# A change to a kernel

A Trainium2 kernel in raw Bass. Each change is traced through the code before it is run; then its result is given, and at the end why.

## The inputs

From the reference program:

~~~python
D_MODEL = 1024
BATCH = 1
SEQ = 256
DEPTH = 2
GRID_W = 64
CTX_LEN = 256
EPS = 1e-6
ROPE_THETA = 10000.0
Q_BLOCK = 128
FOURIER_WIDTH = D_MODEL // 4
FOURIER_GROUPS = 4
FOURIER_GROUP_DIM = FOURIER_WIDTH // FOURIER_GROUPS
DIFF_WIDTH = D_MODEL - FOURIER_WIDTH
DIFF_HEAD_DIM = 64
DIFF_V_DIM = 2 * DIFF_HEAD_DIM
DIFF_HEADS = DIFF_WIDTH // DIFF_V_DIM
IN_WIDTH_EVEN = 3 * DIFF_WIDTH + FOURIER_WIDTH
ATTN_SCALE = DIFF_HEAD_DIM ** -0.5
LAMBDA_STD = 0.1
CONV_WIDTH = 31
D_FF = -(-8 * D_MODEL // (3 * 256)) * 256
HEAD_DIM = 64
CONV_CH = 256
CONV_WIDTH_2 = 3
HGRN_HEADS = 4
HGRN_DK = 64
HGRN_DV = 64
HGRN_QK = HGRN_HEADS * HGRN_DK
HGRN_WIDTH = HGRN_HEADS * HGRN_DV
CHUNK = 64
FOX_HEADS = 8
FOX_WIDTH = FOX_HEADS * HEAD_DIM
MIX_WIDTH = CONV_CH + HGRN_WIDTH + FOX_WIDTH
MIX_IN_SIZES = (CONV_CH, CONV_CH, CONV_CH,
                HGRN_QK, HGRN_QK, HGRN_WIDTH, HGRN_WIDTH,
                FOX_WIDTH, FOX_WIDTH, FOX_WIDTH, FOX_HEADS)
D_FF_2 = 2816
def setup_inputs(seed=0):
    out = dict(first_inputs(seed))
    for name, value in second_inputs(seed + 1).items():
        if name != "x":
            out[name + "_2"] = value
    return out
def setup_inputs(seed=0):
    import zlib
    import numpy as np
    out = dict(_drawn_inputs(seed))
    spreads = {}
    factors = {'ev_lambda_q2': 8.0,
     'od_pw1_b': 6.774,
     'od_dw_b': 3.988,
     'od_ln_b': 5.133,
     'od_pw2_b': 3.319,
     'ffn1_norm_2': 3.728,
     'hgrn_out_gain_2': 7.802,
     'fox_q_gain_2': 8.0,
     'fox_k_gain_2': 8.0,
     'ffn2_norm_2': 5.632}
    for name, (base, spread) in spreads.items():
        noise = np.random.default_rng([zlib.crc32(name.encode()), seed]).standard_normal(out[name].shape)
        drawn = base * np.exp(spread * noise) if base else spread * noise
        out[name] = __import__('jax').numpy.asarray(drawn.astype(out[name].dtype))
    for name, factor in factors.items():
        out[name] = (out[name] * factor).astype(out[name].dtype)
    return out
~~~

## The kernel

This version passes the check below. Parts that the changes do not touch are left out, as marked.

~~~python
from contextlib import ExitStack
import numpy as np
import concourse.bass as bass
from concourse import mybir
F32 = mybir.dt.float32
F32R = mybir.dt.float32r
U8 = mybir.dt.uint8
ALU = mybir.AluOpType
ACT = mybir.ActivationFunctionType
AX = mybir.AxisListType
P = 128
D = 1024
KD = D // P
T = 2
# ... lines 15 to 17 left out
NC = KF // 2
HALF = 256
CH = 2 * HALF
SLAB = 2048
RING = 4
# ... lines 23 to 25 left out
GRID_W, ROPE_THETA, HD = 64, 10000.0, 64
# ... lines 27 to 31 left out
PERIOD = 160
FREQ = PERIOD // 2 + 1
# ... lines 34 to 73 left out
    def up(self, name, key=0, step=1):
        assert (name, key) not in self.table, (name, key)
        shared = SEMAPHORE.get(name, name)
        self.n[shared] = self.n.get(shared, 0) + step
        self.table[name, key] = self.n[shared]
        return self.sem(name), step
    def at(self, name, key=0):
        return self.sem(name), 1 if self.known is None else self.known[name, key]
# ... lines 82 to 84 left out
    slabs, first, dense = [], {}, []
# ... lines 86 to 94 left out
    def add(parts, split=True):
# ... lines 96 to 113 left out
        first[name] = len(dense)
# ... lines 115 to 130 left out
        first[name] = len(dense)
# ... lines 132 to 138 left out
    for half in range(2):
# ... lines 140 to 144 left out
        for half in range(2):
# ... lines 146 to 149 left out
        for half in range(2):
            in_slab(c, half)
    ada(0, 4, 0)
    for half in range(2):
# ... lines 154 to 198 left out
DOWNS = [(4, 0), (NC, 1), (4, 0), (NC, 1), (NC, None), (4, None), (NC, None), (NC, None), (4, None), (NC, None)]
# ... lines 200 to 213 left out
def program(nc, A, out, known):
    ctx = ExitStack()
    with ctx:
        counts = Counts(nc, ctx, known)
        up, at = counts.up, counts.at
# ... lines 219 to 227 left out
        hi = [place(f"hi{r}", [P, SLAB], F32R) for r in range(RING)]
        lo = [place(f"lo{r}", [P, SLAB], F32R) for r in range(RING)]
        X = place("X", [P, T, D])
        scr_at = used_bytes[0]
        XTh = place("XTh", [P, KD, S], F32R)
        XTl = place("XTl", [P, KD, S], F32R)
# ... lines 234 to 243 left out
        COLS = place("COLS", [P, A["cols"].shape[1]])
# ... lines 245 to 261 left out
        bank = [ctx.enter_context(nc.psum_tensor(f"bank{b}", [P, 512], F32)) for b in range(8)]
        acc = [[bank[4 + 2 * t + n] for n in range(2)] for t in range(T)]
        tok = [slice(t * P, (t + 1) * P) for t in range(T)]
# ... lines 265 to 287 left out
        UR = tile_at("UR", [P, T, D], ht_at + 8192)
# ... lines 289 to 295 left out
        FWD = tile_at("FWD", [P, T, T, 2, FREQ], cst_at)
# ... lines 297 to 338 left out
        slabs, first, dense = weight_slabs(A)
# ... lines 340 to 352 left out
        def tensor_engine(pe):
            def ready(d):
                pe.wait_ge(*at("hi", d))
                pe.wait_ge(*at("lo", d))
                return d % RING
            def three(dst, xh, xl, wh, wl, start, stop):
                pe.matmul(dst, xh, wh, start=start, stop=False)
                pe.matmul(dst, xh, wl, start=False, stop=False)
                return pe.matmul(dst, xl, wh, start=False, stop=stop)
            def half_chunk(d, half, groups, signal=True, between=None):
                r = ready(d)
                for k in range(4):
                    if between is not None and k == 2:
                        between()
                    kk = 4 * half + k
# ... lines 368 to 370 left out
                if signal:
                    last.then_inc(*up("used", d))
# ... lines 373 to 391 left out
            def half_gate(l, mod, h, b):
                pe.wait_ge(*at("ones"))
                pe.wait_ge(*at("ada_part", (l, mod, h, KD - 1)))
                pe.matmul(b[:, :], ONES[:, :], ROW[:, h * 512:(h + 1) * 512], start=True,
                          stop=True).then_inc(*up("gate_sum", (l, mod, h)))
            def half_turn(l, mod, h, b):
# ... lines 398 to 405 left out
                pe.wait_ge(*at("ada_part", (l, mod, h, KD - 1)))
# ... lines 407 to 417 left out
            def turn_half(mod, h):
                pe.wait_ge(*at("row", (0, mod, h)))
                for k in range(4):
                    kk = 4 * h + k
# ... lines 422 to 424 left out
            pe.wait_ge(*at("cs"))
# ... lines 426 to 450 left out
            def diff_scores(u):
# ... lines 452 to 454 left out
                for c in range(2):
                    cs = slice(c * HD, (c + 1) * HD)
# ... lines 457 to 584 left out
            def fourier_rows(t):
                r = ready(first["down0"])
                for n in range(2):
                    kk = 2 * DOWN0[0] + n
                    sh, sl = XTh[:, kk, tok[t]], XTl[:, kk, tok[t]]
                    w = [(hi[r][:, n * D + m * 512:n * D + m * 512 + 512], lo[r][:, n * D + m * 512:n * D + m * 512 + 512])
# ... lines 591 to 621 left out
            fourier_rows(1).then_inc(*up("used", first["down0"]))
            def normed_first(p):
                return p in SHIFTED or p == 3
            def turn(p, t):
# ... lines 626 to 628 left out
                elif p == 3:
# ... lines 630 to 638 left out
            def down(p, xh, xl, late, order=None, before=None, after=None):
                nslab, d = DOWNS[p][0], first[f"down{p}"]
                order = order or range(nslab)
                def products(s, t):
                    r = (d + s) % RING
                    for n in range(2):
                        kk = 2 * order[s] + n
                        sh, sl = xh[:, kk, tok[t]], xl[:, kk, tok[t]]
                        w = [(hi[r][:, n * D + m * 512:n * D + m * 512 + 512], lo[r][:, n * D + m * 512:n * D + m * 512 + 512])
# ... lines 648 to 655 left out
                for s in range(1 if p == 0 else 0, nslab - 3):
                    ready(d + s)
# ... lines 658 to 660 left out
                    products(s, 1).then_inc(*up("used", d + s))
# ... lines 662 to 665 left out
                for s in range(nslab - 3, nslab):
                    ready(d + s)
# ... lines 668 to 673 left out
                products(nslab - 3, 1).then_inc(*up("used", d + nslab - 3))
                if p < 9 and not normed_first(p):
                    turn(p, 0)
                products(nslab - 2, 1).then_inc(*up("used", d + nslab - 2))
                if normed_first(p):
                    turn(p, 0)
                products(nslab - 1, 1).then_inc(*up("used", d + nslab - 1))
            def first_chunk(p):
                d = first[f"up{p}"]
                def products(half, t):
                    r = (d + half) % RING
                    for k in range(4):
                        kk = 4 * half + k
                        last = three(bank[t][:, :], XTh[:, kk, tok[t]], XTl[:, kk, tok[t]],
                                     hi[r][:, k * CH:(k + 1) * CH], lo[r][:, k * CH:(k + 1) * CH], kk == 0, kk == KD - 1)
                    return last
                ready(d)
# ... lines 691 to 694 left out
                ready(d + 1)
# ... lines 696 to 698 left out
                products(0, 1).then_inc(*up("used", d))
                products(1, 1).then_inc(*up("used", d + 1))
            def first_chunks(p, between, after):
                d = first[f"up{p}"]
                def products(c, half, t):
                    r = (d + 2 * c + half) % RING
                    for k in range(4):
                        kk = 4 * half + k
                        last = three(bank[2 * c + t][:, :], XTh[:, kk, tok[t]], XTl[:, kk, tok[t]],
                                     hi[r][:, k * CH:(k + 1) * CH], lo[r][:, k * CH:(k + 1) * CH], kk == 0, kk == KD - 1)
# ... lines 709 to 711 left out
                for c in range(2):
                    for half in range(2):
                        ready(d + 2 * c + half)
                        products(c, half, 0)
                        if (c, half) == (1, 0):
# ... lines 717 to 720 left out
                for c in range(2):
                    products(c, 0, 1).then_inc(*up("used", d + 2 * c))
                    if c:
                        between()
                    products(c, 1, 1).then_inc(*up("used", d + 2 * c + 1))
            def x_groups(c):
                return [(bank[2 * (c % 2) + t], XTh, XTl, t) for t in range(T)]
# ... lines 728 to 764 left out
                        half_turn(l, mod, h, bank[1])
                if p in SHIFTED:
                    pe.wait_ge(*at("gate_full", (*FFN_GATE[p], 1)))
                if p == 0:
                    pe.wait_ge(*at("mods", (1, 1, 0, "full")))
                down(p + 1, HTh, HTl, late, after=ada_in_down if p == 0 else None)
            def before_w_out(s):
                pe.wait_ge(*at("o_hi", DOWN0[s]))
                pe.wait_ge(*at("o_lo", DOWN0[s]))
            def last_pair():
                pe.wait_ge(*at("diff_out", N - 1))
# ... lines 776 to 789 stand in the diff
                pe.wait_ge(*at("conv_in", 3))
                if c:
                    pe.wait_ge(*at("conv_row", (c - 1, 1)))
                pe.matmul(bank[6][:, :], INV[0:FREQ + 1, 0, :], ZR[0:FREQ + 1, c, :, :].rearrange("p o n -> p (o n)"),
                          start=True, stop=False)
                pe.wait_ge(*at("conv_zi", c))
                pe.matmul(bank[6][:, :], INV[0:FREQ, 1, :], ZI[c % 2][0:FREQ, :, :].rearrange("p o n -> p (o n)"),
                          start=False, stop=True).then_inc(*up("conv_rows", c))
            d = first["up1"]
            def taps():
                pe.wait_ge(*at("tap_in", 4))
                for cs in range(2):
                    for q in range(4):
                        rows = slice(32 * q, 32 * q + TAPS)
                        last = pe.matmul(bank[4 + q][0:FREQ, cs * HALF:(cs + 1) * HALF], TAPD[rows, cs, :], TAPW[rows, :],
                                         start=True, stop=True, tile_position=(32 * q, 0))
                last.then_inc(*up("tap_freq"))
            first_chunks(1, taps, lambda: None)
            for c in range(1, 4):
                if c == 1:
                    pe.wait_ge(*at("tap_row", 3))
# ... lines 811 to 822 stand in the diff
                for k in (2 * i, 2 * i + 1):
                    for t in range(T):
                        pe.wait_ge(*at("ln_normed", t))
                        last = pe.transpose(bank[i][:, (k % 2) * S + t * P:(k % 2) * S + (t + 1) * P],
                                            CV[:, t, k * P:(k + 1) * P], IDENT[:, :])
                last.then_inc(*up("ln_turned", i))
            def before_pw2(s):
                pe.wait_ge(*at("ln_hi", s))
                pe.wait_ge(*at("ln_lo", s))
            def gate_here():
                pe.wait_ge(*at("ln_silu", 1))
                for h in range(2):
                    half_gate(1, 2, h, bank[h])
            pe.wait_ge(*at("conv_row", (3, 1)))
            pe.wait_ge(*at("mods", (1, 4, 1, "full")))
            down(2, XTh, XTl, gate_here, before=before_pw2)
# ... lines 839 to 855 left out
            def hgrn_products(l, i, lhs, rhs, b):
                for h in range(HG_H):
                    for t in range(T):
                        part = slice((h % 2) * HD, (h % 2 + 1) * HD)
                        o = (2 * t + h // 2) * P
                        last = pe.matmul(bank[b + h % 2][:, o:o + P], lhs[part, h // 2, tok[t]],
                                         rhs[part, h // 2, tok[t]], start=True, stop=True)
                last.then_inc(*up("hg_prod", (l, i)))
            def hgrn_cross(l, b):
                for h in range(HG_H):
                    part = slice((h % 2) * HD, (h % 2 + 1) * HD)
                    o = h // 2 * P
                    last = pe.matmul(bank[b + h % 2][:, o:o + P], K1[part, h // 2, tok[0]], Q1[part, h // 2, tok[1]],
# ... lines 869 to 901 left out
            def fox_scores(l, i):
                b0 = 2 if i % 2 else 4
                places = [(t, (t + 1) * P, 0 if t else 2 * P) for t in (1, 0)]
                for t, n, o in places:
                    for x in range(2):
                        part = slice(64 * x, 64 * x + HD)
                        pe.matmul(bank[b0 + x][:, o:o + n], QKT[part, i, tok[t]], QKT[part, 4 + i, 0:n], start=(t == 1), stop=False)
# ... lines 909 to 911 left out
                for t, n, o in places:
                    for x in range(2):
                        rows, one = slice(64 * x, 64 * x + 64), 2 * i + x
# ... lines 915 to 924 left out
            def fox_values(l, i):
                for x in range(2):
# ... lines 927 to 930 left out
                    v = [UM[:, kt, c:c + HD] for kt in range(T)]
# ... lines 932 to 941 left out
            def mix(p):
# ... lines 943 to 945 left out
                for t in range(T):
                    for k in range(KD):
                        last = pe.matmul(bank[7][:, t * FOX_H:(t + 1) * FOX_H], FULL[:, k, tok[t]], WF[:, k, :],
                                         start=(k == 0), stop=(k == KD - 1))
                last.then_inc(*up("fox_z", l))
                for s in range(2, 12):
# ... lines 952 to 960 left out
                    elif s == 4:
# ... lines 962 to 965 left out
                    elif s == 6:
                        pe.wait_ge(*at("fox_c", l))
                        hgrn_level(l, 1)
                    elif s >= 7:
# ... lines 970 to 975 left out
                    elif s == 10:
# ... lines 977 to 990 left out
                r = ready(d + 12)
                def gate_columns(t):
                    for k in range(KD):
                        wh, wl = hi[r][:, k * HALF:(k + 1) * HALF], lo[r][:, k * HALF:(k + 1) * HALF]
                        last = three(bank[t][:, 0:HALF], XTh[:, k, tok[t]], XTl[:, k, tok[t]], wh, wl, k == 0, k == KD - 1)
# ... lines 996 to 1003 left out
                gate_columns(1).then_inc(*up("used", d + 12))
                e, sums = first[f"down{p + 1}"], sums_of(p + 1)
                def result(s, t, parts=(0, 1)):
                    q = ready(e + s)
                    pe.wait_ge(*at("y_hi", (l, s)))
                    pe.wait_ge(*at("y_lo", (l, s)))
                    for n in parts:
                        kk = 2 * s + n
                        sh, sl = XTh[:, kk, tok[t]], XTl[:, kk, tok[t]]
                        w = [(hi[q][:, n * D + m * 512:n * D + m * 512 + 512], lo[q][:, n * D + m * 512:n * D + m * 512 + 512])
# ... lines 1014 to 1044 left out
                result(0, 1).then_inc(*up("used", e))
# ... lines 1046 to 1052 left out
                result(1, 1, (1,)).then_inc(*up("used", e + 1))
                result(2, 1).then_inc(*up("used", e + 2))
                turn(p + 1, 0)
                result(3, 1).then_inc(*up("used", e + 3))
# ... lines 1057 to 1060 left out
        def scalar_engine(act):
            def split(d):
                if d >= len(dense):
                    return
                g, r = dense[d], d % RING
                act.wait_ge(*at(f"landed{g % RAW}", (g, 1)))
                if d >= RING:
                    act.wait_ge(*at("used", d - RING))
                act.activation(hi[r][:, :], raw[g % RAW][:, :], ACT.Copy).then_inc(*up("hi", d))
            def ada_row(h, b):
                act.wait_ge(*at("ada_turned", (0, 3, h)))
                act.wait_ge(*at("ada_used", (0, 4, 2 * h + 1)))
                act.activation(ROW[0:98, h * CH:(h + 1) * CH], b[0:98, :], ACT.Copy).then_inc(*up("row", (0, 4, h)))
            def bias_rows(l, mod):
                act.dma_start(GATE[:, int(mod == 5), :],
                              A["ada_b"][l, mod * D:(mod + 1) * D].partition_broadcast(P)).then_inc(*up(f"bias{mod}", l, 16))
# ... lines 1077 to 1079 left out
            act.dma_start(COLS[:, :], A["cols"]).then_inc(*up("cols_in", 0, 16))
# ... lines 1081 to 1085 left out
            act.activation(CS[:, :, 0:2], col("c", 2 * KD).rearrange("p (c k) -> p k c", c=2), ACT.Silu).then_inc(*up("cs"))
            junk = FULL[:, 0:4, :].rearrange("p k s -> p (k s)")
            def squares(n, src, loaded):
                act.wait_ge(*at(loaded))
                for t in range(T):
# ... lines 1091 to 1093 left out
                    act.activation(ST[:, o:o + 1], ST[:, o:o + 1], ACT.Sqrt, scale=1.0 / D,
                                   bias=col("eps", 1)).then_inc(*up("std_in", (n, t)))
# ... lines 1096 to 1118 left out
            def from_x(c):
                a, b2 = COLS5[c]
                b = bank[2] if c == 1 else bank[0]
                act.wait_ge(*(at("used", d + 2 * c + 1) if c < 2 else at("x_pass", c)))
                if c == 1:
                    act.activation(UROW[:, 0, a:a + HALF], b[:, 0:HALF], ACT.Copy)
                    last = act.activation(UROW[:, 0, b2:b2 + HALF], b[:, HALF:CH], ACT.Copy)
                else:
                    last = act.activation(UROW[:, 0, a:a + CH], b[:, :], ACT.Copy)
                last.then_inc(*up("uc_act", (c, "x")))
            def from_ctx(c):
                o = COLS5[c][0] - DW
                act.wait_ge(*at("used", d + 2 * c + 1))
                act.activation(CROW[:, 0, o:o + CH], bank[2][:, :], ACT.Copy).then_inc(*up("uc_act", (c, "c")))
# ... lines 1133 to 1174 left out
            def diff_softmax(u):
# ... lines 1176 to 1180 left out
                for c, pb in ((0, P0[j]), (1, P1[j])):
                    act.activation(pb[:, :], bank[scored[j][c]][:, :], ACT.Exp, bias=st[:, c:c + 1],
# ... lines 1183 to 1197 left out
            def pair_norm(i, n):
                ss = SS[:, :, 2 * i:2 * i + 2 * n]
                act.wait_ge(*at("diff_sq", 4 * (i + n) - 1))
                act.activation(ss, ss, ACT.Sqrt, scale=1.0 / VD, bias=col("eps", 1)).then_inc(*up("diff_std", i))
            def four(step):
# ... lines 1203 to 1206 left out
                elif step == 2:
                    act.wait_ge(*at("four_c"))
                    act.activation(ZT[:, :, :], b[:, :].rearrange("p (m s) -> p m s", m=2), ACT.Copy).then_inc(*up("four_z"))
            def o_high(i):
                k = 2 * (i % 2)
                high("o_hi", i, XTh[:, 2 * i:2 * i + 2, :], OT[:, k:k + 2, :], at("o_full", i))
# ... lines 1213 to 1242 left out
            def rows(p, t):
# ... lines 1244 to 1249 left out
                act.activation(st, st, ACT.Sqrt, scale=1.0 / D, bias=col("eps", 1)).then_inc(*up("std", (p, t)))
            def turn(p, t):
                for h in range(2):
                    ks = slice(4 * h, 4 * h + 4)
                    high("xt_hi", (p, t, h), XTh[:, ks, tok[t]], FULL[:, ks, tok[t]], at("full", (p, t, h)))
            def down(p, late, after=None):
# ... lines 1256 to 1258 left out
                for s in range(nslab - 3):
                    if late is not None and s == 0:
                        late()
                    split(d + s + RING)
# ... lines 1263 to 1267 left out
                split(d + nslab - 3 + RING)
                split(d + nslab - 2 + RING)
                if two_first(p):
                    split(d + nslab - 1 + RING)
                rows(p, 1)
            def first_chunk(p):
                d = first[f"up{p}"]
                turn(p, 1)
                if not two_first(p):
                    split(d - 1 + RING)
                if p not in SHIFTED:
# ... lines 1279 to 1282 left out
                    act.activation(ST[:, 0:T], ST[:, 0:T], ACT.Sqrt, scale=1.0 / D, bias=col("eps", 1)).then_inc(*up("std2", p))
                if p in FFNS:
                    table(ACT.Silu, (p, "silu"))
                split(d + RING)
            def ffn(p):
# ... lines 1288 to 1292 left out
                for c in range(NC):
                    if c == 0:
# ... lines 1295 to 1301 left out
                        elif p == 2:
                            act.wait_ge(*at("added", (1, 1)))
                            bias_rows(1, 5)
                    else:
                        split(d + 2 * c + RING)
                        turn_chunk(c - 1, bank[4])
                    act.wait_ge(*at("used", d + 2 * c + 1))
# ... lines 1309 to 1311 left out
                    split(d + 2 * c + 1 + RING)
# ... lines 1313 to 1319 left out
            ffn(0)
            def conv_row(c, t):
                act.wait_ge(*at("conv_rows", c))
                act.activation(CV[:, t, c * HALF:(c + 1) * HALF], bank[6][:, t * HALF:(t + 1) * HALF], ACT.Copy,
                               accum_out=LN[:, t, c:c + 1]).then_inc(*up("conv_row", (c, t)))
            d = first["up1"]
            for c in range(4):
                if c == 0:
                    first_chunk(1)
                    act.wait_ge(*at("tap_freq"))
                    for q in range(4):
# ... lines 1331 to 1337 stand in the diff
                            conv_row(c - 2, t)
# ... lines 1339 to 1344 stand in the diff
                conv_row(2, t)
            for t in range(T):
                conv_row(3, t)
            junk2 = FULL[:, 0:4, :].rearrange("p k s -> p (k s)")
            for t in range(T):
                act.wait_ge(*at("ln_mean", t))
                if t:
                    act.wait_ge(*at("ln_sq", 0))
                act.activation(junk2, CV[:, t, :], ACT.Square, bias=LN[:, t, 5:6],
                               accum_out=LN[:, t, 6:7]).then_inc(*up("ln_sq", t))
                act.wait_ge(*at("ln_sq", t))
                act.activation(LN[:, t, 7:8], LN[:, t, 6:7], ACT.Sqrt, scale=1.0 / D,
                               bias=col("eps", 1)).then_inc(*up("ln_std", t))
            table(ACT.Silu, "ln_silu")
            for i in range(4):
                act.wait_ge(*at("ln_turned", i))
                for k in (2 * i, 2 * i + 1):
                    last = act.activation(FULL[:, k, :], bank[i][:, (k % 2) * S:(k % 2 + 1) * S], ACT.Silu,
                                          scale=col("od_ln_g")[:, k:k + 1], bias=col("od_ln_b")[:, k:k + 1])
                last.then_inc(*up("ln_silu", i))
                high("ln_hi", i, XTh[:, 2 * i:2 * i + 2, :], FULL[:, 2 * i:2 * i + 2, :], at("ln_silu", i))
# ... lines 1366 to 1381 left out
            def fox_softmax(l, i):
                b0 = 2 if i % 2 else 4
                act.wait_ge(*at("fox_low", (l, i)))
                for x in range(2):
                    if i >= 2:
                        act.wait_ge(*at("fox_pturned", (l, i - 2, x)))
                    for t in (1, 0):
                        n, o = (t + 1) * P, 0 if t else 2 * P
                        last = act.activation(FP[i % 2][x][:, o:o + n], bank[b0 + x][:, o:o + n], ACT.Exp,
                                              bias=fox_stat(i, 3 * x + (0 if t else 2), 1), accum_out=fox_stat(i, 6 + 2 * x + t, 1))
# ... lines 1392 to 1407 left out
            def mix(p):
                l, d = MIXES[p], first[f"up{p}"]
                def rows_of(c):
                    act.wait_ge(*at("used", d + 2 * c + 1))
# ... lines 1412 to 1475 left out
                act.wait_ge(*at("used", d + 12))
# ... lines 1477 to 1480 left out
                high("y_hi", (l, 0), XTh[:, 0:2, :], CBT[:, :, :], at("c3_out", l))
# ... lines 1482 to 1495 left out
                high("y_hi", (l, 1), XTh[:, 2:4, :], bank[4][:, :].rearrange("p (k s) -> p k s", k=2), at("y_turned", (l, 1)))
# ... lines 1497 to 1501 left out
                high("y_hi", (l, 2), XTh[:, 4:6, :], bank[2][:, :].rearrange("p (k s) -> p k s", k=2), at("y_turned", (l, 2)))
                split(d + 16)
                fox_values(l, 3)
                high("y_hi", (l, 3), XTh[:, 6:8, :], bank[3][:, :].rearrange("p (k s) -> p k s", k=2), at("y_turned", (l, 3)))
# ... lines 1506 to 1513 left out
        def vector_engine(dve):
            def split(d):
                if d >= len(dense):
                    return
                g, r = dense[d], d % RING
                dve.wait_ge(*at(f"landed{g % RAW}", (g, 1)))
                if d >= RING:
                    dve.wait_ge(*at("used", d - RING))
                dve.wait_ge(*at("hi", d))
                dve.tensor_tensor(lo[r][:, :], raw[g % RAW][:, :], hi[r][:, :].bitcast(F32), ALU.subtract).then_inc(*up("lo", d))
            def ada_mods(l, mod, b):
                n = (0, 1, None, 2, 3)[mod]
                sums = b[:, 0:2 * KD].rearrange("p (k c) -> p k c", c=2)
                o = vec[f"ada_b{l}"] + mod * KD
                bias = COLS[:, o:o + KD]
                dve.wait_ge(*at("ada_turned", (l, mod)))
                dve.tensor_tensor(MODS[:, l, n, :], sums[:, :, 0], bias, ALU.add).then_inc(*up("mods", (l, n, 0)))
# ... lines 1531 to 1535 left out
            def ada_quarter(l, mod, s):
                g, h = first["ada", l, mod, s], s // 2
                w = raw[g % RAW][:, :].rearrange("p (k n) -> p k n", k=4)
                part = ROW[:, h * CH:(h + 1) * CH]
                dve.wait_ge(*at(f"landed{g % RAW}", (g, 1)))
                if s % 2 == 0:
# ... lines 1542 to 1544 left out
                    elif mod == 5 and l == 0:
# ... lines 1546 to 1549 left out
                for k in range(4):
                    kk = 4 * (s % 2) + k
                    if kk == 0:
                        m = dve.tensor_scalar(part, w[:, k, :], CS[:, kk, 0:1], None, ALU.mult)
                    else:
                        dve.wait_ge(*at("ada_part", (l, mod, h, kk - 1)))
                        m = dve.scalar_tensor_tensor(out=part, in0=w[:, k, :], scalar=CS[:, kk, 0:1], in1=part, op0=ALU.mult,
                                                     op1=ALU.add)
                    m.then_inc(*up("ada_part", (l, mod, h, kk)))
            def half_mods(l, mod, h, b):
# ... lines 1560 to 1562 left out
                bias = COLS[:, o + 4 * h:o + 4 * h + 4]
                dve.wait_ge(*at("ada_turned", (l, mod, h)))
                if n % 2 == 0:
                    dve.tensor_tensor(MODS[:, l, n, ks], sums[:, ks, 0], bias, ALU.add).then_inc(*up("mods", (l, mod, h, "full")))
                    return
                gain = col(f"mix{l}" if n == 1 else f"ffn{l}")
                dve.tensor_tensor(MODS[:, l, n, ks], sums[:, ks, 0], bias, ALU.add).then_inc(*up("mods", (l, mod, h, "sum")))
# ... lines 1570 to 1572 left out
            def half_gate(l, mod, h, b):
                part = GATE[:, int(mod == 5), h * 512:(h + 1) * 512]
                dve.wait_ge(*at(f"bias{mod}", l))
                dve.wait_ge(*at("gate_sum", (l, mod, h)))
                dve.tensor_tensor(part, b[:, :], part, ALU.add).then_inc(*up("gate_full", (l, mod, h)))
            def first_mods(mod, h):
# ... lines 1579 to 1581 left out
                bias = COLS[:, o + 4 * h:o + 4 * h + 4]
                dve.wait_ge(*at("ada_turned", (0, mod, h)))
                dve.tensor_tensor(MODC[:, mod, ks], sums[:, ks, 1], bias, ALU.add).then_inc(*up("modc", (mod, name)))
                dve.tensor_tensor(MODS[:, 0, mod, ks], sums[:, ks, 0], bias, ALU.add).then_inc(*up("mods", (0, mod, name, 0)))
# ... lines 1586 to 1633 left out
            def from_x(c):
                a, b2 = COLS5[c]
                b = bank[3] if c == 1 else bank[1]
                dve.wait_ge(*(at("used", d + 2 * c + 1) if c < 2 else at("x_pass", c)))
# ... lines 1638 to 1643 left out
            def from_ctx(c):
                o = COLS5[c][0] - DW
                dve.wait_ge(*at("used", d + 2 * c + 1))
                dve.tensor_copy(CROW[:, 1, o:o + CH], bank[3][:, :]).then_inc(*up("uc_dve", (c, "c")))
# ... lines 1648 to 1758 left out
            def o_low(i):
                k = 2 * (i % 2)
                ks = slice(2 * i, 2 * i + 2)
                low("o_lo", i, XTl[:, ks, :], OT[:, k:k + 2, :], XTh[:, ks, :], at("o_hi", i))
# ... lines 1763 to 1793 left out
            def residual(p, t):
# ... lines 1795 to 1799 left out
                else:
                    dve.wait_ge(*at("used", first[f"down{p}"] + DOWNS[p][0] - 1))
                for n in range(2):
                    cols = slice(n * 512, n * 512 + 512)
                    src = sums_of(p)[t][n][:, :]
                    if gate is None:
                        half = 0.5 if DOWNS[p][0] == NC else 1.0
                        last = dve.scalar_tensor_tensor(out=X[:, t, cols], in0=src, scalar=half, in1=X[:, t, cols],
                                                        op0=ALU.mult, op1=ALU.add)
                    else:
                        if p == 2:
                            dve.tensor_tensor(XN[:, t, cols], src, B2[:, cols], ALU.add).then_inc(*up("down_bias", (t, n)))
                            dve.wait_ge(*at("down_bias", (t, n)))
                            src = XN[:, t, cols]
                        last = dve.tensor_tensor(XN[:, t, cols], src, GATE[:, gate, cols], ALU.mult)
# ... lines 1815 to 1819 left out
            def rows(p, t):
                residual(p, t)
                if t == 1 and two_first(p):
                    split(first[f"up{p}"] - 1 + RING)
# ... lines 1824 to 1834 left out
            def turn(p, t):
                for h in range(2):
                    b = turn_bank(p, t, h)
                    ks = slice(4 * h, 4 * h + 4)
                    dve.wait_ge(*at("turned", (p, t, h)))
                    if p in SHIFTED:
                        l, n = SHIFTED[p]
                        for k in range(4):
                            kk = 4 * h + k
                            last = dve.tensor_scalar(FULL[:, kk, tok[t]], b[:, k * P:(k + 1) * P], MODS[:, l, n + 1, kk:kk + 1],
                                                     MODS[:, l, n, kk:kk + 1], ALU.mult, ALU.add)
                    else:
                        last = dve.tensor_tensor(FULL[:, ks, tok[t]], b[:, :].rearrange("p (k s) -> p k s", k=4),
                                                 col(GAINS[p])[:, ks].unsqueeze(2).broadcast_to([P, 4, P]), ALU.mult)
                    last.then_inc(*up("full", (p, t, h)))
                for h in range(2):
                    ks = slice(4 * h, 4 * h + 4)
                    low("xt_lo", (p, t, h), XTl[:, ks, tok[t]], FULL[:, ks, tok[t]], XTh[:, ks, tok[t]],
                        at("xt_hi", (p, t, h)))
            def down(p, late, after=None):
                nslab, d = DOWNS[p][0], first[f"down{p}"]
                for s in range(nslab - 3):
                    if late is not None and s == 0:
                        late()
                    split(d + s + RING)
# ... lines 1860 to 1864 left out
                if p - 1 in MIXES:
                    rows(p, 1)
                    split(d + nslab - 3 + RING)
                else:
                    split(d + nslab - 3 + RING)
                    split(d + nslab - 2 + RING)
                    rows(p, 1)
            def first_chunk(p):
                d = first[f"up{p}"]
                turn(p, 1)
                if p - 1 in MIXES:
                    split(d - 2 + RING)
                if not two_first(p):
                    split(d - 1 + RING)
# ... lines 1879 to 1881 left out
                split(d + RING)
            def ffn(p, during=None):
# ... lines 1884 to 1893 left out
                for c in range(NC):
# ... lines 1895 to 1898 left out
                    else:
                        split(d + 2 * c + RING)
# ... lines 1901 to 1903 left out
                    for t in range(T):
                        b = bank[2 * (c % 2) + t]
                        dve.wait_ge(*at("gated_ffn", (f, c, t)))
                        if p in SHIFTED:
                            last = dve.tensor_tensor(HID[:, t, :], SG[:, t, :], b[:, HALF:CH], ALU.mult)
                        else:
                            last = dve.scalar_tensor_tensor(out=HID[:, t, :], in0=b[:, HALF:CH], scalar=ST[:, t:t + 1],
                                                            in1=SG[:, t, :], op0=ALU.mult, op1=ALU.mult)
                        last.then_inc(*up("hidden", (f, c, t)))
                    split(d + 2 * c + 1 + RING)
# ... lines 1914 to 1928 left out
            def multiply(c):
                cos, sin = (bank[4 + n][0:FREQ, :].rearrange("p (o n) -> p o n", o=T) for n in range(2))
                wc, ws = (WH[0:FREQ, n, c * HALF:(c + 1) * HALF].unsqueeze(1).broadcast_to([FREQ, T, HALF]) for n in range(2))
                zr, zi, p0, p1 = ZR[0:FREQ, c, :, :], ZI[c % 2][0:FREQ, :, :], ZP[0][0:FREQ, :, :], ZP[1][0:FREQ, :, :]
                dve.wait_ge(*at("tap_row", 3))
                dve.wait_ge(*at("conv_freq", c))
                if c >= 1:
                    dve.wait_ge(*at("conv_zi", c - 1))
                if c >= 2:
                    dve.wait_ge(*at("conv_rows", c - 2))
                dve.tensor_tensor(zr, cos, wc, ALU.mult)
                dve.tensor_tensor(p0, sin, ws, ALU.mult).then_inc(*up("conv_part", (c, 0)))
                dve.wait_ge(*at("conv_part", (c, 0)))
                dve.tensor_tensor(zr, zr, p0, ALU.add).then_inc(*up("conv_zr", c))
                dve.tensor_tensor(zi, sin, wc, ALU.mult)
                dve.tensor_tensor(p1, cos, ws, ALU.mult).then_inc(*up("conv_part", (c, 1)))
                dve.wait_ge(*at("conv_part", (c, 1)))
                dve.tensor_tensor(zi, zi, p1, ALU.subtract).then_inc(*up("conv_zi", c))
            d = first["up1"]
            for c in range(4):
# ... lines 1949 to 1969 stand in the diff
                    ada_quarter(*unit)
            multiply(3)
            split(d + 7 + RING)
            for t in range(T):
                dve.wait_ge(*at("conv_row", (3, t)))
                dve.tensor_reduce(LN[:, t, 4:5], LN[:, t, 0:4], AX.X, ALU.add).then_inc(*up("ln_sum", t))
                dve.wait_ge(*at("ln_sum", t))
                dve.tensor_scalar(LN[:, t, 5:6], LN[:, t, 4:5], -1.0 / D, None, ALU.mult).then_inc(*up("ln_mean", t))
            for t in range(T):
                dve.wait_ge(*at("ln_std", t))
# ... lines 1980 to 1984 left out
            for i in range(4):
                low("ln_lo", i, XTl[:, 2 * i:2 * i + 2, :], FULL[:, 2 * i:2 * i + 2, :], XTh[:, 2 * i:2 * i + 2, :],
# ... lines 1987 to 2095 left out
            def hgrn_heads(l, step):
# ... lines 2097 to 2105 left out
                elif step == 1:
# ... lines 2107 to 2116 left out
            def mix(p):
                l, d = MIXES[p], first[f"up{p}"]
                qk = UM[:, :, o_fq:o_fv]
                def rows_of(c):
                    dve.wait_ge(*at("used", d + 2 * c + 1))
# ... lines 2122 to 2174 left out
                for o in (32, 96):
                    rows = slice(o, o + 32)
# ... lines 2177 to 2266 left out
        def gpsimd_engine(pool):
            pool.memset(CS[:, :, :], 0.0).then_inc(*up("cs_zero"))
            pool.memset(ONES[:, :], 1.0).then_inc(*up("ones"))
            pool.wait_ge(*at("used", first["w_in"] + 9))
# ... lines 2271 to 2280 left out
            pool.dma_start(FWD[:, :, :, :, :], A["forward"]).then_inc(*up("conv_const", 0, 16))
            pool.dma_start(INV[:, :, :], A["inverse"]).then_inc(*up("conv_const", 1, 16))
# ... lines 2283 to 2287 left out
            pool.dma_start(ZR[FREQ:FREQ + 1, :, :, :], A["conv_bias"]).then_inc(*up("conv_in", 3, 16))
# ... lines 2289 to 2322 left out
        def sync_engine(sp):
            for g, (_, parts) in enumerate(slabs):
                r = g % RAW
                if g >= RAW:
# ... lines 2327 to 2333 left out
                    else:
                        sp.wait_ge(*at("hi", freed))
                        sp.wait_ge(*at("lo", freed))
                for n, (dst, src) in enumerate(parts(raw[r])):
                    sp.dma_start(dst, src).then_inc(*up(f"landed{r}", (g, n), 16))
            for t in range(T):
                sp.wait_ge(*at("added", (9, t)))
                sp.dma_start(out[0, tok[t], :], X[:, t, :]).then_inc(*up("stored", t, 16))
# ... lines 2342 to 2348 left out
def constants():
# ... lines 2350 to 2363 left out
    for kt in range(T):
# ... lines 2365 to 2393 left out
    row = np.repeat(np.arange(rows, dtype=np.float32), GRID_W)
    colm = np.tile(np.arange(GRID_W, dtype=np.float32), rows)
    half = HD // 2
# ... lines 2397 to 2407 left out
def columns(inputs):
# ... lines 2409 to 2430 left out
    bias = np.asarray(inputs["od_dw_b"])[0].reshape(1, 4, 1, HALF)
# ... lines 2432 to 2451 left out
~~~

## The check

Each version is built for the chip and then run in the instruction-level simulator with its race detector on. The run must end, and the outputs must be finite and agree with the reference within bounds. A version can fail by a data race, a semaphore race, a deadlock, NaN or inf, wrong values, a read of memory that it has not written, or a refusal by the build. The simulator fills memory that was never written with NaN and refuses most reads of bytes that still belong to an earlier tile.

## Change 1, to the kernel above

~~~diff
--- before.py
+++ after.py
@@ -776,14 +776,31 @@
                 turn_pair(2, bank[3])
             down(0, XTh, XTl, last_pair, DOWN0, before_w_out)
             ffn(0)
-            def forward(c):
+            def forward(c, kts=(0, 1)):
                 pe.wait_ge(*at("conv_const", 1))
-                for o in range(T):
-                    for kt in range(T):
-                        pe.wait_ge(*at("gated", (c, kt)))
-                        for cs in range(2):
-                            last = pe.matmul(bank[4 + cs][0:FREQ, o * HALF:(o + 1) * HALF], FWD[:, kt, o, cs, :],
-                                             UR[:, kt, c * HALF:(c + 1) * HALF], start=(kt == 0), stop=(kt == T - 1))
+                cols = slice(c * HALF, (c + 1) * HALF)
+                def tile(t):
+                    for cs in range(2):
+                        pe.matmul(bank[4 + cs][0:FREQ, t * HALF:(t + 1) * HALF], FWD[:, t, t, cs, :], UR[:, t, cols],
+                                  start=(t == 0), stop=False)
+                def edges(first):
+                    for kt, cs in ((1, first), (0, 1 - first)):
+                        o, r = 1 - kt, 96 * (1 - kt)
+                        last = pe.matmul(bank[4 + cs][0:FREQ, o * HALF:(o + 1) * HALF], FWD[r:r + 32, kt, o, cs, :],
+                                         UR[r:r + 32, kt, cols], start=False, stop=(first == 1), tile_position=(r, 0))
+                        if first == 0:
+                            last.then_inc(*up("conv_edge", (c, kt)))
+                    return last
+                if 0 in kts:
+                    pe.wait_ge(*at("gated", (c, 0)))
+                    tile(0)
+                if 1 not in kts:
+                    return
+                pe.wait_ge(*at("gated", (c, 1)))
+                edges(0)
+                tile(1)
+                pe.wait_ge(*at("conv_edge", (c, 0)))
+                last = edges(1)
                 last.then_inc(*up("conv_freq", c))
             def inverse(c):
                 pe.wait_ge(*at("conv_zr", c))
@@ -811,12 +828,29 @@
                     forward(0)
                     continue
                 pe.wait_ge(*at("biased", (c - 2, 1, 1)))
+                if c == 3:
+                    break
                 half_chunk(d + 2 * c, 0, x_groups(c))
                 inverse(c - 2)
                 forward(c - 1)
                 half_chunk(d + 2 * c + 1, 1, x_groups(c))
+            for t in range(T):
+                for half in range(2):
+                    r = ready(d + 6 + half)
+                    for k in range(4):
+                        kk = 4 * half + k
+                        last = three(bank[2 + t][:, :], XTh[:, kk, tok[t]], XTl[:, kk, tok[t]], hi[r][:, k * CH:(k + 1) * CH],
+                                     lo[r][:, k * CH:(k + 1) * CH], kk == 0, kk == KD - 1)
+                    if t == 1:
+                        last.then_inc(*up("used", d + 6 + half))
+                if t == 0:
+                    last.then_inc(*up("conv_first"))
+                    inverse(1)
+                    forward(2)
+            pe.wait_ge(*at("conv_zi", 2))
+            forward(3, (0,))
+            forward(3, (1,))
             inverse(2)
-            forward(3)
             inverse(3)
             pe.wait_ge(*at("biased", (3, 1, 1)))
             for i in range(4):
@@ -1331,7 +1365,7 @@
                         act.activation(WH[0:FREQ, :, q * HALF:(q + 1) * HALF],
                                        bank[4 + q][0:FREQ, :].rearrange("p (c n) -> p c n", c=2),
                                        ACT.Copy).then_inc(*up("tap_row", q))
-                else:
+                elif c < 3:
                     split(d + 2 * c + RING)
                     if c >= 2:
                         for t in range(T):
@@ -1339,6 +1373,11 @@
                 for t in range(T):
                     act.wait_ge(*at("biased", (c, t, 0)))
                     act.activation(SG[:, t, :], SG[:, t, :], ACT.Sigmoid).then_inc(*up("sigmoid", (c, t)))
+                    if (c, t) == (3, 0):
+                        for n in range(T):
+                            conv_row(1, n)
+                if c == 3:
+                    split(d + 2 * c + RING)
                 split(d + 2 * c + 1 + RING)
             table(ACT.Sqrt, "ln_sqrt")
             for t in range(T):
@@ -1949,21 +1988,35 @@
                 if c == 0:
                     first_chunk(1)
                     dve.wait_ge(*at("conv_in", 3))
-                else:
+                elif c < 3:
                     multiply(c - 1)
                     split(d + 2 * c - 1 + RING)
-                dve.wait_ge(*at("used", d + 2 * c + 1))
-                if c:
-                    dve.wait_ge(*at("gated", (c - 1, 1)))
                 cs, gs = slice(c * HALF, (c + 1) * HALF), slice(D + c * HALF, D + (c + 1) * HALF)
-                for t in range(T):
+                def bias(t):
                     b = bank[2 * (c % 2) + t]
                     dve.tensor_tensor(SG[:, t, :], b[:, HALF:CH], B1[:, gs], ALU.add).then_inc(*up("biased", (c, t, 0)))
                     dve.tensor_tensor(HID[:, t, :], b[:, 0:HALF], B1[:, cs], ALU.add).then_inc(*up("biased", (c, t, 1)))
-                for t in range(T):
+                def gated(t):
                     dve.wait_ge(*at("sigmoid", (c, t)))
                     dve.wait_ge(*at("biased", (c, t, 1)))
                     dve.tensor_tensor(UR[:, t, cs], HID[:, t, :], SG[:, t, :], ALU.mult).then_inc(*up("gated", (c, t)))
+                if c:
+                    dve.wait_ge(*at("gated", (c - 1, 1)))
+                if c < 3:
+                    dve.wait_ge(*at("used", d + 2 * c + 1))
+                    for t in range(T):
+                        bias(t)
+                    for t in range(T):
+                        gated(t)
+                else:
+                    dve.wait_ge(*at("conv_first"))
+                    bias(0)
+                    gated(0)
+                    multiply(2)
+                    dve.wait_ge(*at("used", d + 7))
+                    bias(1)
+                    gated(1)
+                    split(d + 5 + RING)
                 if c:
                     split(d + 2 * c + RING)
                 for unit in CONV_ADA[c]:
~~~

### Trace

1. Hunks in order.
   - PE `forward`: the dense kt×o product becomes two 128-row tiles (kt = o) plus 32-row edge products at rows 0 and 96. It touches banks 4 and 5, `FWD` and `UR`, the new semaphore `conv_edge`, and a `kts` argument.
   - PE loop: chunk 3 is split by token tile into banks 2 and 3, with the new `conv_first`. `forward(3)` moves ahead of `inverse(2)` behind a `conv_zi` 2 wait.
   - ACT: at c = 3, `split(d+10)` moves after the sigmoids and `conv_row(1, ·)` moves after sigmoid (3,0).
   - DVE: `bias` and `gated` become helpers. At c = 3, `multiply(2)` moves between tile 0 and tile 1, and `split(d+9)` moves after `gated(1)`.

2. Arithmetic of `forward`. PERIOD is 160 and the conv width is 31, so an output tile of 128 tokens needs 15 neighbours on each side (158 ≤ 160). For o=0 the neighbour is kt=1, tokens 0..14. The code takes `r = 96*(1-kt)` = 0, rows 0..31. For o=1 the neighbour is kt=0, rows 113..127, and the code takes rows 96..127. The dropped rows lie outside the window, so their `FWD` entries should be zero. The `constants()` lines are left out, but the printed sizes agree with that geometry.

3. Coverage of four blocks: (kt,cs) pairs are `((1, first), (0, 1 - first))`.
   - edges(0): kt=1 to bank 4, o=0; kt=0 to bank 5, o=1.
   - edges(1): kt=1 to bank 5, o=0; kt=0 to bank 4, o=1.
   - Each of the four bank×half blocks gets its own tile and exactly one edge. Complete.

4. Do the written-bits survive? `tile(0)` has start=True in banks 4 and 5. By the Trainium skill's PSUM page this clears the bits of the whole bank on the written quadrants (81 partitions, three quadrants), then sets columns 0..255. In edges(0), bank 4 o=0 adds. Bank 5 o=1 finds clear bits and overwrites. In `tile(1)`, start=False: bank 4 o=1 is clear and overwrites, while bank 5 o=1 adds to the edge. edges(1) adds in both banks. No start comes after the first, so no partial sum is lost. Stop is set once per bank in edges(1). Bank 4 o=0 and bank 5 o=1 end without a stop of their own, but the same page says `last_mm` behaves as 0x0.

5. Could two row tiles meet in one bank? Within one edges call, rows 0 and rows 96 write different banks. Across calls, bank 4 is written from row tile 0 in edges(0) and from row tile 96 in edges(1), and bank 5 the reverse. Between them stands `pe.wait_ge(*at("conv_edge", (c, 0)))`. Increments go kt=1 then kt=0, so key (c,0) is count 2c+2, the second of the pair, and it covers both. The full tiles occupy all row groups, the edge's included, so they cannot run beside an edge. The TensorE page says matmuls start and complete in program order, so `conv_freq` on the final edge covers the earlier ones too. Operand form: K=32 at row 0 or 96 with 81 columns matches the taps' `tile_position=(32 * q, 0)`. Legal.

6. Reads of `UR`: edges(0) needs kt=1 and kt=0. It follows the waits on `gated` (c,1) and, earlier in PE order, (c,0). For forward(3) the (3,0) wait sits in the first call, also earlier on PE.

7. Banks 4 and 5 reuse. forward(1) and forward(2) follow inverse(0) and inverse(1), which wait `conv_zi` 0 and 1. forward(3) now precedes inverse(2), so could it overwrite banks that `multiply(2)` reads? The added `pe.wait_ge(*at("conv_zi", 2))` covers it: the subtract follows a wait on `conv_part` (2,1), and all four reads of cos and sin come before that on DVE.

8. Banks 2 and 3 for chunk 3. `biased` (1,1,1) is still awaited before the `break`, and the chunk-1 reads of both banks come earlier in DVE order. Tile 0 writes bank 2 over d+6 and d+7, 8 values of k, start at kk=0 and stop at 7. `conv_first` is on its last matmul, so `bias(0)` reads a finished bank 2. Then t=1 writes bank 3 while DVE reads bank 2. `used` d+6 and d+7 are raised only in the t=1 pass, so the ring slots are not refilled between passes. `used` d+7 guards `bias(1)`. Order of `used` stays d+4, d+5, d+6, d+7.

9. Is there a cycle at c = 3?
   - PE tile 0 needs hi and lo of d+6 and d+7. ACT makes them at c=1; DVE makes d+6 at c=1 and d+7 at c=2. They need `used` d+2 and d+3, from `first_chunks`.
   - `conv_first` releases bias(0), then ACT sigmoid (3,0), then DVE gated(0).
   - PE inverse(1) waits `conv_zr` 1 and `conv_zi` 1 (DVE at c=2) and `conv_row` (0,1) (ACT at c=2). forward(2) waits `gated` (2,1), from c=2. None of these needs c=3 work.
   - ACT conv_row(1) waits `conv_rows` 1 from inverse(1). DVE multiply(2) waits `conv_freq` 2, `conv_zi` 1 and `conv_rows` 0.
   - PE t=1, DVE bias(1), ACT sigmoid (3,1), DVE gated(1), then PE forward(3).
   - inverse(2) needs `conv_row` (1,1), already issued on ACT. DVE multiply(3) waits `conv_freq` 3 and `conv_rows` 1. inverse(3) needs `conv_row` (2,1), which ACT runs after its loop. No cycle.

10. Split order. DVE: d+8 at c=2, then d+9, d+10, and d+11 after `multiply(3)`: the same order as before. ACT: d+8, d+9 at c=2, then d+10 and d+11. ACT's d+9 waits `used` d+5 and its landing, and every earlier slab in DVE order is consumed by the end of c=2. ACT's d+10 waits `used` d+6 from the t=1 pass, which needs nothing from ACT after sigmoid (3,0). The sync queue is unchanged.

11. SBUF scratch. At c=3 `bias` overwrites `SG` and `HID`; the wait on `gated` (2,1) stays in front. `gated` waits `sigmoid` and `biased`. `ZI[0]` in multiply(2) is guarded by `conv_rows` 0, `ZI[1]` in multiply(3) by `conv_rows` 1. `ZP` is covered by the `conv_zi` c-1 wait. Bank 6: inverse(2) waits `conv_row` (1,1), so ACT has read inverse(1). `conv_row` increments keep the order (0,·), (1,·), (2,·), (3,·): at c=3 the `elif c < 3` skips the old call, so (1,·) is issued once.

12. Removed wait check: `used` d+2c+1 remains for c<3 and is replaced by `conv_first` for tile 0 only. The closures take `c`, `cs` and `gs` in the same trip, so late binding does no harm. Two more semaphores are added. The full list of names is left out, so their number cannot be summed.

13. Weighing. The riskiest access is the edge pair writing banks 4 and 5 from row tiles 0 and 96; the `conv_edge` (c, 0) wait closes it. Next is forward(3) ahead of inverse(2), closed by the `conv_zi` 2 wait. What stays open is the unseen `FWD` contents, the semaphore count and whether a group without its own stop is accepted. The printed lines show no fault, so the forecast is that the version passes.

Verdict before the run: it passes the check (chance of passing: 80 in 100).

### Result

The version passed the check. It also gave the right result on a Trainium2 chip.

## Why change 1 passed

A near version failed with a data race:

~~~text
PsumBankConflict: PSUM bank conflict (core 0): PE WRITE(bank5) and the earlier PE WRITE(bank5) both use PSUM bank 5, partitions 0-31, and nothing orders them: the earlier instruction is PE instruction #1782 and engine PE is only synchronized with PE instructions through #1766. PSUM collision: two Tensor Engine matmuls from different row tiles (stationary operands at SBUF partitions 96 and 0, tiling mode 32x128) write the same PSUM bank quadrant (partitions 0-80 and 0-80) without ordering. The PE array runs different row tiles of one tiling mode concurrently; on trn2 this is NRT error 1004 (PSUM_COLLISION) at 4 or more fp32 columns per matmul and silently wrong sums at 1-2 columns.
[cut]
~~~

From that version to this one:

~~~diff
--- before.py
+++ after.py
@@ -789,4 +789,6 @@
                         last = pe.matmul(bank[4 + cs][0:FREQ, o * HALF:(o + 1) * HALF], FWD[r:r + 32, kt, o, cs, :],
                                          UR[r:r + 32, kt, cols], start=False, stop=(first == 1), tile_position=(r, 0))
+                        if first == 0:
+                            last.then_inc(*up("conv_edge", (c, kt)))
                     return last
                 if 0 in kts:
@@ -798,4 +800,5 @@
                 edges(0)
                 tile(1)
+                pe.wait_ge(*at("conv_edge", (c, 0)))
                 last = edges(1)
                 last.then_inc(*up("conv_freq", c))
~~~

The riskiest point is banks 4 and 5 in `forward`, which take edge products from two row tiles. `edges(0)` writes bank 4 from row 0 and bank 5 from row 96; `edges(1)` writes bank 5 from row 0 and bank 4 from row 96. `pe.wait_ge(*at("conv_edge", (c, 0)))` keeps the calls apart: key (c, 0) is the second increment of its pair, after both edges of `edges(0)`.

The near version lacked only those increments and that wait. Its message reports two PE writes to bank 5, with stationary operands at partitions 96 and 0 and PE synchronised only through #1766, short of the earlier #1782. The pair is likely the kt=0 edge of `edges(0)` and the kt=1 edge of `edges(1)`. `tile(1)` between them did not count as ordering.

The rule comes from the message, and the Trainium skill's PSUM page agrees: different row tiles of one tiling mode must not write one bank and quadrant at once, and software must order them. The sums hold because the only start is in `tile(0)`; later blocks overwrite where bits are clear and add where they are set. The early `forward(3, (0,))` is covered by `pe.wait_ge(*at("conv_zi", 2))`.

The trace in hindsight. The forecast was right. Step 5 decided it: it asked whether two row tiles meet in one bank, named both banks and closed the question with the `conv_edge` wait, the line whose absence failed the near version. Its count 2c+2 holds when recounted (2 at c=0, 8 at c=3), provided `conv_edge` shares no semaphore.



Steps 2 and 12 rested on left-out lines: the contents of `FWD` and the semaphore list. The passing run settles for this build that the dropped rows do no harm, that the semaphores fit, and that blocks without their own stop are accepted. Correct results on the chip agree.

To carry over. When a matmul is cut into row tiles at different SBUF partitions that accumulate into one PSUM bank and quadrant, check that a semaphore wait or an explicit drain separates writes from different row tiles of one tiling mode; in the near version a full-height matmul standing between them did not satisfy the race detector.
